# A change to a kernel

A Trainium2 kernel in raw Bass. Each change is traced through the code before it is run; then its result is given, and at the end why.

## The inputs

From the reference program:

~~~python
D_MODEL = 1024
BATCH = 1
SEQ = 512
DEPTH = 1
CHUNK = 64
N_META = 16
Q_BLOCK = 128
HEAD_DIM = 64
ROPE_DIM = HEAD_DIM // 4
ROPE_THETA = 500000.0
SB_HEADS = 8
DSA_HEADS = 8
KV_LATENT = 128
NOPE_DIM = HEAD_DIM - ROPE_DIM
IDX_HEADS = 8
IDX_DIM = 64
TOPK_MAX = 256
N_GROUPS = 4
EXP_PER_GROUP = 8
N_EXPERTS = N_GROUPS * EXP_PER_GROUP
TOP_E = 2
D_EXPERT = 512
EXPERT_BLOCK = 128
NORM_EPS = 1e-6
SB_W = SB_HEADS * HEAD_DIM
DSA_W = DSA_HEADS * HEAD_DIM
SPLITS = (SB_W, SB_W, SB_W, DSA_W, KV_LATENT, ROPE_DIM, IDX_HEADS * IDX_DIM, IDX_DIM, IDX_HEADS, D_MODEL, D_MODEL)
IN_WIDTH = 3 * SB_W + DSA_W + KV_LATENT + ROPE_DIM + IDX_HEADS * IDX_DIM + IDX_DIM + IDX_HEADS + 2 * D_MODEL
D_MIX = D_MODEL
CONV_CH = D_MIX // 2
CONV_GROUPS = 8
CONV_K = 3
N_HEADS = 8
N_KV_HEADS = 2
ATTN_WIDTH = N_HEADS * HEAD_DIM
KV_WIDTH = N_KV_HEADS * HEAD_DIM
IN_WIDTH_2 = 3 * CONV_CH + ATTN_WIDTH + 2 * KV_WIDTH
WINDOW = 128
BLOCK = 128
N_BUCKETS = 32
MAX_DISTANCE = 128
def setup_inputs(seed=0):
    out = dict(first_inputs(seed))
    for name, value in second_inputs(seed + 1).items():
        if name != "x":
            out[name + "_2"] = value
    return out
def setup_inputs(seed=0):
    import zlib
    import numpy as np
    out = dict(_drawn_inputs(seed))
    spreads = {}
    factors = {'b_group': 2.943,
     'b_router': 2.982,
     'q_norm_g_2': 4.786,
     'k_norm_g_2': 4.656,
     'sinks_2': 200.0}
    for name, (base, spread) in spreads.items():
        noise = np.random.default_rng([zlib.crc32(name.encode()), seed]).standard_normal(out[name].shape)
        drawn = base * np.exp(spread * noise) if base else spread * noise
        out[name] = jnp.asarray(drawn.astype(out[name].dtype))
    for name, factor in factors.items():
        out[name] = (out[name] * factor).astype(out[name].dtype)
    return out
~~~

## The kernel

This version passes the check below. Parts that the changes do not touch are left out, as marked.

~~~python
import numpy as np
import concourse.bass as bass
from concourse import mybir
from concourse.alu_op_type import AluOpType as ALU
from contextlib import ExitStack
from functools import partial
F32 = mybir.dt.float32
F32R = mybir.dt.float32r
U32 = mybir.dt.uint32
I32 = mybir.dt.int32
ACT = mybir.ActivationFunctionType
AX = mybir.AxisListType.X
# ... lines 13 to 16 left out
class Steps:
    def __init__(self, sem, by):
        self.sem, self.by, self.n, self.at, self.total = sem, by, 0, {}, None
    def __call__(self, *name):
        self.n += self.by
        if name:
            if self.total is None:
# ... lines 24 to 28 left out
    def __getitem__(self, name):
        name = name if isinstance(name, tuple) else (name,)
        return self.sem, 1 if self.total is None else self.at[name]
    def now(self):
        return self.sem, self.n
    def end(self):
        return self.sem, 1 if self.total is None else self.total
# ... lines 36 to 38 left out
    def then_inc(self, sem, value):
        return self
# ... lines 41 to 45 left out
    def wait_ge(self, sem, value):
        if value > self.seen.get(id(sem), 0):
            self.seen[id(sem)] = value
            if not self.counting:
                self.eng.wait_ge(sem, value)
# ... lines 51 to 86 left out
ARENA = 53200
RING = 4096
O_TEMP = 16384
# ... lines 90 to 101 left out
class Stage:
    def __init__(self, counter, name, engines):
        has = engines.split()
        self.pe = counter(name + "_pe") if "pe" in has else None
        self.ac = counter(name + "_act") if "ac" in has else None
        self.dv = counter(name + "_dve") if "dv" in has else None
        self.po = counter(name + "_pool") if "po" in has else None
    def all(self):
        return [x for x in (self.pe, self.ac, self.dv, self.po) if x is not None]
# ... lines 111 to 113 left out
def build(nc, A, ctx):
    with nc.sbuf_tensor("arena", [128, ARENA], F32) as AR:
        pass
    PS = ctx.enter_context(nc.psum_tensor("psum", [128, 8, 512], F32))
# ... lines 118 to 124 left out
    def alias(off, words):
        if (off, words) not in names:
            with ExitStack() as before:
                if off:
                    before.enter_context(nc.sbuf_tensor(f"before_{off}_{words}", [128, off], F32))
                with nc.sbuf_tensor(f"rounded_{off}_{words}", [128, words], F32R) as r:
# ... lines 131 to 134 left out
    def at(off, n):
        return AR[:, off:off + n]
    def at3(off, a, b):
        return AR[:, off:off + a * b].rearrange("p (a b) -> p a b", a=a)
# ... lines 139 to 193 left out
    xb = nc.dram_tensor("xb", [ROWS, 1024], F32, kind="Internal").ap()
    yb = nc.dram_tensor("yb", [ROWS, 1024], F32, kind="Internal").ap()
    d_in, d_tab, d_zero, d_rot = (dma_counter(x) for x in ("in", "tables", "zero", "rotated"))
    ring = [dma_counter(f"ring{i}") for i in range(9)]
    def fetch(sp, slot, off, src, *name):
        sp.dma_start(out=at(off, src.shape[1] if len(src.shape) == 2 else 4096), in_=src).then_inc(*ring[slot](*name))
    FULL, XONLY = halves(TK), [(0, T)]
    def inputs_sp(sp):
        sp.dma_start(out=XT[:, :, 0:META], in_=A["metaT"].rearrange("(k p) t -> p k t", p=128)).then_inc(*d_in())
        sp.dma_start(out=XT[:, :, META:TK], in_=A["xT"].rearrange("(k p) t -> p k t", p=128)).then_inc(*d_in())
        sp.dma_start(out=CST, in_=A["cst"]).then_inc(*d_in())
        sp.dma_start(out=VEC, in_=A["vec"]).then_inc(*d_in())
        sp.dma_start(out=COS, in_=A["cos"]).then_inc(*d_tab())
        sp.dma_start(out=SIN, in_=A["sin"]).then_inc(*d_tab())
        sp.dma_start(out=WUK, in_=A["wukT"]).then_inc(*d_tab())
        sp.dma_start(out=WUV, in_=A["wuv"]).then_inc(*d_tab())
# ... lines 210 to 214 left out
        sp.dma_start(out=ybt[0:128 * n0, :].rearrange("(n p) c -> p n c", p=128),
                     in_=ZERO.unsqueeze(1).to_broadcast([128, n0, 512])).then_inc(*d_zero())
# ... lines 217 to 219 left out
        sp.dma_start(out=xb.rearrange("r (a c) -> (r a) c", a=2)[0:128 * nz, :].rearrange("(n p) c -> p n c", p=128),
                     in_=ZERO.unsqueeze(1).to_broadcast([128, nz, 512])).then_inc(*d_zero())
# ... lines 222 to 230 left out
    def norm_ac(ac, S, X, c0, n, squares, r):
        nb, last = squares.shape[1], len(halves(n)) - 1
        for k in (0, 2, 4, 6):
            if k >= nb:
                ac.wait_ge(*S.pe["sum", k - nb, last])
# ... lines 236 to 238 left out
    def norm_dv(dv, S, X, c0, n, U, gain, squares, r, bank):
        nb, hs = squares.shape[1], halves(n)
        last = len(hs) - 1
        for k in (1, 3, 5, 7):
            if k >= nb:
                dv.wait_ge(*S.pe["sum", k - nb, last])
            x = X[:, k, c0:c0 + n]
            dv.tensor_tensor(squares[:, k % nb, 0:n], x, x, ALU.mult).then_inc(*S.dv("square", k))
        dv.wait_ge(*S.pe["sum", 7, last])
        for i, (a, w) in enumerate(hs):
            dv.tensor_scalar(r[:, a:a + w], PS[:, bank + i, 0:w], 1.0 / 1024, EPS, ALU.mult, ALU.add).then_inc(
                *(S.dv("mean") if i == last else S.dv()))
# ... lines 251 to 284 left out
    def proj_raw(j):
        if j < 16:
            p = (0, 1, 3, 4)[j // 4]
            return ring2(p)[:, :, 128 * (j % 4):128 * (j % 4) + 128], ring[p % 2]["wp1", p]
        if j == 16:
            return at3(RING, 8, 136)[:, :, 0:128], ring[1]["wp1s"]
        return ring2(0)[:, :, 128 * (j - 17):128 * (j - 17) + 128], ring[0]["wp1", 5]
    def proj_sp(sp):
        for p, free in ((2, P.dv["split", 3]), (3, P.dv["split", 7]), (4, P.pe["vm"])):
            sp.wait_ge(*free)
            fetch(sp, p % 2, (p % 2) * RING, A["wp1"][p], "wp1", p)
        sp.wait_ge(*P.dv["split", 11])
        fetch(sp, 1, RING, A["wp1s"], "wp1s")
        sp.wait_ge(*P.dv["split", 15])
        fetch(sp, 0, 0, A["wp1"][5], "wp1", 5)
        sp.wait_ge(*P.dv["split", 16])
        sp.wait_ge(*P.pe["wi"])
        fetch(sp, 1, RING, A["wada"][1], "wada", 1)
        sp.wait_ge(*P.dv["split", 20])
# ... lines 304 to 311 left out
        sp.dma_start(out=KI[48:64, :], in_=RK[0:16, :]).then_inc(*d_rot())
        sp.dma_start(out=KI[112:128, :], in_=RK[0:16, :]).then_inc(*d_rot())
    def proj_pe(pe):
        bank = [None] * 8
        def claim(*bs):
            for b in bs:
                if bank[b] is not None:
                    pe.wait_ge(*bank[b])
        def project(j, b, hs, base):
            pe.wait_ge(*P.dv["split", j])
# ... lines 322 to 338 left out
        pe.wait_ge(*ring[0]["wp1", 2])
# ... lines 340 to 364 left out
        bank[0] = P.ac["rb raw"]
        project(13, 4, FULL, 0)
        bank[4] = bank[5] = P.ac["kr raw"]
        swapped(P.ac["rb raw"], "rb swapped", [1], 128, XONLY, RB)
        project(14, 2, FULL, 0)
        bank[2] = bank[3] = P.ac["ckt"]
        swapped(P.ac["kr raw"], "kr swapped", [6, 7], 128, FULL, KR)
# ... lines 372 to 382 left out
        bank[6] = P.ac["ri raw"]
# ... lines 384 to 397 left out
        swapped(P.ac["ri raw"], "ri swapped", [7], 128, XONLY, RI)
# ... lines 399 to 409 left out
    def proj_ac(ac):
        made = [0]
        def ahead(j):
            while made[0] < min(j + 3, CHUNKS):
                i = made[0]
                made[0] += 1
                raw, there = proj_raw(i)
# ... lines 417 to 419 left out
                ac.activation(parts(WSP1[i % 3], 8)[:, 0], raw, ACT.Copy).then_inc(*P.ac("split", i))
# ... lines 421 to 446 left out
        ac.activation(RB, PS[:, 0, :], ACT.Copy, scale=0.125).then_inc(*P.ac("rb raw"))
        ahead(13)
        ac.wait_ge(*P.pe["chunk", 13])
        ac.activation(pair(KR), PS[:, 4:6, 0:264], ACT.Copy).then_inc(*P.ac("kr raw"))
# ... lines 451 to 459 left out
        ac.activation(RI, PS[:, 6, :], ACT.Copy).then_inc(*P.ac("ri raw"))
# ... lines 461 to 471 left out
    def proj_dv(dv):
        made = [0]
        def ahead(j):
            while made[0] < min(j + 3, CHUNKS):
                i = made[0]
                made[0] += 1
                raw, there = proj_raw(i)
                v = parts(WSP1[i % 3], 8)
                dv.wait_ge(*there)
                dv.wait_ge(*P.ac["split", i])
                dv.tensor_tensor(v[:, 1], raw, v[:, 0].bitcast(F32), ALU.subtract).then_inc(*P.dv("split", i))
# ... lines 483 to 555 left out
    S = Stage(counter, "stick", "pe ac dv po")
# ... lines 557 to 582 left out
    def stick_pe(pe):
        bank = [None] * 8
        def claim(*bs):
            for b in bs:
                if bank[b] is not None:
# ... lines 588 to 673 left out
    def stick_dv(dv):
        step = [0]
        def ada(count):
            for _ in range(count):
# ... lines 678 to 682 left out
                if k == 0:
                    dv.wait_ge(*ring[c % 4]["wada", c])
# ... lines 685 to 768 left out
    def sparse_pe(pe):
        bank = [None] * 8
        made = [0]
        def claim(*bs):
            for b in bs:
                if bank[b] is not None:
                    pe.wait_ge(*bank[b])
        def gate():
# ... lines 777 to 779 left out
            pe.wait_ge(*ring[(i // 4) % 2]["gates", i // 4])
# ... lines 781 to 845 left out
    def sparse_ac(ac):
# ... lines 847 to 864 left out
        before = None
        for n in range(4):
# ... lines 867 to 870 left out
            for g in range(2):
# ... lines 872 to 876 left out
                for k in range(0, n + 2, 2):
                    m = 128 if k <= n else 16
                    if before is not None:
# ... lines 880 to 892 left out
    def sparse_dv(dv):
# ... lines 894 to 928 left out
        before = None
        for n in range(4):
# ... lines 931 to 938 left out
            for g in range(2):
                for h in range(4):
# ... lines 941 to 943 left out
                    if before is not None:
# ... lines 945 to 968 left out
    def sparse_po(po):
        before = None
        for n in range(4):
            for g in range(2):
                if before is not None:
# ... lines 974 to 991 left out
    def up_raw(j):
        if j < 8:
            x, m = j % 2, j // 2
            return at3(x * RING, 4, 1024)[:, :, 256 * m:256 * m + 256], ring[x]["up", x], 4
        i, c = (j - 8) // 4, j % 4
        return at3(WO[i], 8, 512)[:, :, 128 * c:128 * c + 128], ring[(4, 0)[i]]["wo", i], 8
# ... lines 998 to 1000 left out
        sp.dma_start(out=WGR[:, :, 0:36], in_=A["wgr"].rearrange("p (k e) -> p k e", k=8)).then_inc(*d_rt())
        sp.dma_start(out=BGR, in_=A["bgr"]).then_inc(*d_rt())
        sp.dma_start(out=SNK, in_=A["snk"]).then_inc(*d_rt())
        sp.dma_start(out=RB8[0:32, :], in_=A["relb"]).then_inc(*d_rt())
        sp.dma_start(out=HOT[0:32, :], in_=A["hot"]).then_inc(*d_rt())
        sp.dma_start(out=GFF, in_=A["gffn"]).then_inc(*d_rt())
# ... lines 1007 to 1055 left out
    def up_ac(ac):
        made = [0]
        def ahead(j):
            while made[0] < min(j + 4, 16):
                i = made[0]
                made[0] += 1
                raw, there, kk = up_raw(i)
# ... lines 1063 to 1065 left out
                ac.activation(parts(WSPU[i % 4], kk)[:, 0], raw, ACT.Copy).then_inc(*U.ac("w", i))
# ... lines 1067 to 1088 left out
    def up_dv(dv):
        made = [0]
        def ahead(j):
            while made[0] < min(j + 4, 16):
                i = made[0]
                made[0] += 1
                raw, there, kk = up_raw(i)
# ... lines 1096 to 1098 left out
                dv.tensor_tensor(v[:, 1], raw, v[:, 0].bitcast(F32), ALU.subtract).then_inc(*U.dv("w", i))
# ... lines 1100 to 1192 left out
    def fetch_expert(sp, i):
        s, off = PLACES[i % 9]
        sp.dma_start(out=at(off, 4096), in_=A[MATS[i % 3]][i // 3].rearrange(ROWS_IN[i % 3], p=128)).then_inc(
            *ring[s]("expert", i))
# ... lines 1197 to 1407 left out
    def experts_pe(pe):
        for e in range(-1, 32):
# ... lines 1410 to 1415 left out
            if up < 32:
                for m in range(2):
                    pe.wait_ge(*ring[PLACES[(3 * up + m) % 9][0]]["expert", 3 * up + m])
# ... lines 1419 to 1436 left out
            pe.wait_ge(*ring[PLACES[(3 * e + 2) % 9][0]]["expert", 3 * e + 2])
# ... lines 1438 to 1652 left out
        sp.dma_start(out=rs, in_=RSC).then_inc(*d_bias("rs"))
# ... lines 1654 to 1676 left out
    RSC = AR[0:8, o:o + 384]; o += 384
# ... lines 1678 to 1692 left out
    rs = nc.dram_tensor("rs", [8, 384], F32, kind="Internal").ap()
# ... lines 1694 to 1775 left out
    def mix_raw(j):
        if j < 2:
            return at3(RING, 8, 256)[:, :, 128 * j:128 * j + 128], ring[1]["win2s"]
        if j < 6:
            return at3(0, 8, 512)[:, :, 128 * (j - 2):128 * (j - 2) + 128], ring[0]["win2", 0]
        if j < 18:
            p, c = 1 + (j - 6) // 4, (j - 6) % 4
            return at3((p % 2) * RING, 8, 512)[:, :, 128 * c:128 * c + 128], ring[p % 2]["win2", p]
        p, c = (j - 18) // 4, (j - 18) % 4
        return at3(p * RING, 8, 512)[:, :, 128 * c:128 * c + 128], ring[p]["wout2", p]
    def mix_sp(sp):
        for p, last in ((1, 1), (2, 5), (3, 9)):
            sp.wait_ge(*F.dv["w", last])
            fetch(sp, p % 2, (p % 2) * RING, A["win2"][p], "win2", p)
        for p, last in ((0, 13), (1, 17)):
            sp.wait_ge(*F.dv["w", last])
# ... lines 1792 to 1795 left out
    def splits_ac(ac):
        made = [0]
        def ahead(j):
            while made[0] < min(j, 26):
                i = made[0]
                made[0] += 1
                raw, there = mix_raw(i)
# ... lines 1803 to 1805 left out
                ac.activation(parts(WSPF[i % 4], 8)[:, 0], raw, ACT.Copy).then_inc(*F.ac("w", i))
        return ahead
    def splits_dv(dv):
        made = [0]
        def ahead(j):
            while made[0] < min(j, 26):
                i = made[0]
                made[0] += 1
                raw, there = mix_raw(i)
# ... lines 1815 to 1817 left out
                dv.tensor_tensor(v[:, 1], raw, v[:, 0].bitcast(F32), ALU.subtract).then_inc(*F.dv("w", i))
# ... lines 1819 to 1824 left out
    def mix_pe(pe):
        final_pe(pe)
        before = [None] * 8
        def claim(b):
            if before[b] is not None:
# ... lines 1830 to 1945 left out
        def there(k):
            return F.dv["conv split", k // 2] if k < 4 else F.dv["y split", 3]
# ... lines 1948 to 1953 left out
        before[3] = F.dv["score", 3]
# ... lines 1955 to 1962 left out
        before[0], before[1], before[2], before[6] = F.dv["mean", 3], F.dv["normed", 3], F.dv["normed", 3], F.ac["y square", 3]
# ... lines 1964 to 1981 left out
    def mix_ac(ac):
# ... lines 1983 to 2027 left out
        def normed(r):
            ac.wait_ge(*F.dv["normed", r])
            for y in range(2):
                ac.activation(parts(YZ[y], 2)[:, 0, :, 128 * r:128 * r + 128], YT2[:, 2 * y:2 * y + 2, 128 * r:128 * r + 128],
                              ACT.Copy).then_inc(*F.ac("y split", r, y))
        def conv_split(i):
# ... lines 2034 to 2038 left out
            ac.activation(parts(HCR[i], 2)[:, 0], YC[:, 2 * i:2 * i + 2, :], ACT.Copy).then_inc(*F.ac("conv split", i))
# ... lines 2040 to 2076 left out
    def mix_dv(dv):
# ... lines 2078 to 2143 left out
        def split(r):
            for y in range(2):
                v = parts(YZ[y], 2)[:, :, :, 128 * r:128 * r + 128]
                dv.wait_ge(*F.ac["y split", r, y])
                dv.tensor_tensor(v[:, 1], YT2[:, 2 * y:2 * y + 2, 128 * r:128 * r + 128], v[:, 0].bitcast(F32),
                                 ALU.subtract).then_inc(*(F.dv("y split", r) if y else F.dv()))
        def conv_split(i):
            v = parts(HCR[i], 2)
            dv.wait_ge(*F.ac["conv split", i])
            dv.tensor_tensor(v[:, 1], YC[:, 2 * i:2 * i + 2, :], v[:, 0].bitcast(F32), ALU.subtract).then_inc(
                *F.dv("conv split", i))
        dv.wait_ge(*d_bias.end())
        for i in range(12):
# ... lines 2157 to 2179 left out
                normed(SCALES[i])
            if i in TURNED:
                turned(TURNED[i])
            if i in SCALES:
                split(SCALES[i])
            if i in SCORE:
                score(SCORE[i])
            if i in MEANS:
                means(MEANS[i])
            if i == 10:
                conv_split(0)
        ahead(22)
        normed(2)
        split(2)
        means(3)
        normed(3)
        split(3)
        conv_split(1)
        for i in range(8):
            ahead(22 + i)
            dv.wait_ge(*F.pe["chunk", 18 + i])
            dv.scalar_tensor_tensor(X[:, i, :], PS[:, OUT_BANK[i], :], MOD[:, 16 + i:17 + i], X[:, i, :], ALU.mult,
                                    ALU.add).then_inc(*F.dv("x", i))
        wait_all(dv, F)
    def mix_po(po):
        wait_all(po, F)
    N3, K = Stage(counter, "norm3", "pe ac dv"), Stage(counter, "keys", "pe ac dv")
    d_keys, d_xs, d_hl, d_hrest, d_xl = (dma_counter(x) for x in ("keys", "xs", "hl", "hrest", "xl"))
    H2 = at3(OW, 8, T)
    KEYS = at3(O_TEMP + 1536, 16, 128)
# ... lines 2210 to 2216 stand in the diff
    SS = [at3(o + 512 * i, 4, 128) for i in range(2)]; o += 1024
    TM = at3(o, 4, 128); o += 512
    OG = [O_TEMP, 0]
    assert o <= 2 * O_TEMP
    o = 2 * O_TEMP
    SV = at(o, 1024).rearrange("p (n h k) -> p n h k", n=4, h=16); o += 1024
    SI = at(o, 1024).rearrange("p (n h k) -> p n h k", n=4, h=16); o += 1024
    SF = at(o, 1024).rearrange("p (n h k) -> p n h k", n=4, h=16); o += 1024
    CU, CV = at3(o, 4, 64), at3(o + 256, 4, 64); o += 512
    EQ = [at(o + 2048 * i, 2048).rearrange("p (h k i) -> p h k i", h=8, k=16) for i in range(2)]; o += 4096
    O_IT = o
    IT = [at(o + 512 * i, 512) for i in range(3)]; o += 1536
    TV, TI = (at(o + 512 * i, 512).rearrange("p (n h k) -> p n h k", n=4, h=8) for i in range(2)); o += 1024
    PX = at3(o, 8, 16); o += 128
    PI = [at3(o + 128 * i, 8, 16) for i in range(4)]; o += 512
    NA, NW = at(o, 512), at(o + 512, 512); o += 1024
    IAB = [at(o + 128 * i, 128) for i in range(2)]; o += 256
    SMX = at(o, 8); o += 8
    assert o <= O_CST, o
    NB = 4
    o = 52624
    PXS = at(o, 128); o += 128
    IDX = at(o, 128); o += 128
    IDXT = at(o, 128); o += 128
    PXS2 = at(o, SMALL_T); o += SMALL_T
    IDX2 = at(o, SMALL_T); o += SMALL_T
    IDXT2 = at(o, SMALL_T); o += SMALL_T
    assert o <= ARENA
    NUM2 = at(OW + 4096, 128)
    NUMF = at(OW + 4352, 128)
# ... lines 2247 to 2258 left out
    es = nc.dram_tensor("es", [128, 8 * DT], F32, kind="Internal").ap()
# ... lines 2260 to 2279 left out
        sp.dma_start(out=KEYS, in_=A["keysT"]).then_inc(*d_keys())
# ... lines 2281 to 2283 left out
        sp.dma_start(out=xs, in_=X).then_inc(*d_xs("xs"))
        sp.dma_start(out=hs, in_=H2).then_inc(*d_xs("hs"))
# ... lines 2286 to 2294 left out
        sp.dma_start(out=es[:, 0:6 * DT], in_=at(RING + 2048, 6 * DT)).then_inc(*d_es())
        sp.wait_ge(*Y.ac["out", 7])
        sp.dma_start(out=es[:, 6 * DT:8 * DT], in_=at(0, 2 * DT)).then_inc(*d_es())
    def keys_pe(pe):
# ... lines 2299 to 2311 left out
        for c in range(16):
            i, f = c // 4, c % 4
            pe.wait_ge(*ring[WQ[i]]["wq", i])
# ... lines 2315 to 2374 left out
    def keys_dv(dv):
        def own():
            dv.wait_ge(*K.dv.now())
        def sums(h):
# ... lines 2379 to 2381 left out
            for a0, a1, w, c in ((1, 4, 8, 16), (4, 8, 4, 40)):
                m = a1 - a0
                dv.tensor_tensor(CU[:, :, c:c + m * w].rearrange("p n (a b) -> p n a b", a=m),
                                 va[:, :, a0:a1].unsqueeze(3).to_broadcast([128, 4, m, w]),
# ... lines 2386 to 2417 left out
            mine = [(SS[c % 2][:, n, :], TM[:, n, :], SV[:, n, c, :], SI[:, n, c, :]) for n in range(4)]
            top16(mine + cands, "best", c)
        top16(sums(7), "best", 16)
        own()
        dv.tensor_copy(SF, SI.bitcast(U32)).then_inc(*K.dv("index"))
        wait_all(dv, K)
    def keys_po(po):
        for y in range(4):
            po.wait_ge(*Y.ac["rows", y])
            v = first_rows(y)
            po.tensor_tensor(v[:, 1], H2[:, 2 * y:2 * y + 2, 0:DT], v[:, 0].bitcast(F32), ALU.subtract).then_inc(*Y.po("rows", y))
        for u in range(8):
            po.wait_ge(*Y.ac["upper", u])
            po.tensor_tensor(FUL[u][:, :], at(FU[u] + 1024, 1024), FUH[u][:, :].bitcast(F32), ALU.subtract).then_inc(
                *Y.po("lower", u))
        wait_all(po, K)
        po.wait_ge(*d_xs["hs"])
    G = Stage(counter, "gather", "pe ac dv po")
    d_gd = [[dma_counter(f"gd{i}{j}") for j in range(4)] for i in range(2)]
    d_small = dma_counter("small")
    d_first = dma_counter("first")
    SPL = [alias(2048 * i, 2048) for i in range(5)]
    o = 10240 + 2048
    late = [o + 2 * DT * i for i in range(4)]; o += 8 * DT
    rows = [o]; o += 1024
    assert o <= 16384
    late = [O_TEMP + 2 * DT * i for i in range(3)] + late
    assert late[2] + 2 * DT <= O_TEMP + 2048
    rows += [O_TEMP + 2048 + 1024 * i for i in range(6)]
# ... lines 2447 to 2453 stand in the diff
    assert o <= 2 * O_TEMP
    o = 2 * O_TEMP
    HSR = [alias(o + 4 * DT * i, 4 * DT) for i in range(4)]; o += 16 * DT
    early += [o, o + 2 * DT]; o += 4 * DT
    ZS, WT = at(o, 128), at(o + 128, 128); o += 256
    Z2, WT2 = at(o, SMALL_T), at(o + SMALL_T, SMALL_T); o += 2 * SMALL_T
    early += [o]; o += 2 * DT
    assert o <= O_IT
    FB = late[3]
    assert late[6] == FB + 6 * DT
    GGR = [alias(x, 2 * DT) for x in early + late[3:6] + late[0:1] + late[6:7] + late[1:3]]
    o = OW
    GE = [at(o + DT * i, DT) for i in range(3)]; o += 3 * DT
    H2T = at(o, 1024); o += 1024
    H2T2 = at(o, 1024); o += 1024
    QUARTER_OF = [0, 0, 0, 1, 1, 2, 2, 3, 3]
    ROWS_OF = [at(x, 1024) for x in [o, o + 1024] + rows]
    H2S = at3(o, 8, 512 - DT)
    assert o + 2048 <= 52624
    LEAD = 3
    QUADS_OF = (32, 32, 16)
# ... lines 2475 to 2480 stand in the diff
        return n, q4 - CHOICE[n]
    def tile_of(q4):
# ... lines 2483 to 2489 stand in the diff
        return 2 if q4 % 4 == 2 else 1
    PARTS = ((0, 0), (0, 4), (1, 0), (1, 4))
    def own_indices(n, s, h):
        v = SF[:, n].rearrange("p (h s) k -> p h s k", s=2)
        return v[:, h:h + 4, s, :].unsqueeze(2).to_broadcast([128, 4, 16, 16])
    def gather_pe(pe):
        def turn(n):
            pe.wait_ge(*(G.dv["pair", n, 1, 4] if n < 2 else G.dv["number", n]))
            if n:
                pe.wait_ge(*G.dv["it", n - 1])
            for s in range(3 if n < 3 else 0):
                src = IAB[s] if s < 2 else PX.rearrange("p h k -> p (h k)")
                ins = pe.transpose(PS[:, 7, 128 * s:128 * s + 128], src, IDENT)
            if n > 1:
                ins = pe.transpose(PS[:, 7, 384:512], NUMF, IDENT)
            ins.then_inc(*G.pe("turn", n))
        turn(0)
        pe.wait_ge(*Y.ac["out", 7])
        for m in range(3):
            for x4 in range(QUADS_OF[m]):
                q4 = FIRST[m] + x4
                i, b = q4 % NB, q4 % 6
                pe.wait_ge(*G.dv["hot", q4])
                pe.wait_ge(*G.po["hot", q4])
                pe.wait_ge(*G.ac["hot", q4])
                if q4 > 5:
                    pe.wait_ge(*G.ac["g", q4 - 6])
                for x in range(4):
                    ins = pe.matmul(PS[:, b, 128 * x:128 * x + 128], BH[i][:, x, :], AH[i][:, x, :], True, True)
                ins.then_inc(*G.pe("g", q4))
                n, step = chosen_in(q4)
                if step == TURN:
                    turn(n)
    def gather_ac(ac):
        def exps(n):
            ac.wait_ge(*G.dv["px", n])
            ac.activation(PX, PX, ACT.Exp).then_inc(*G.ac("px", n))
        def one_hots(q4):
            i, t0, m = q4 % NB, 4 * q4, tile_of(q4)
            ac.wait_ge(*G.dv["it", m])
            if q4 >= NB:
                ac.wait_ge(*G.pe["g", q4 - NB])
            t = t0 + 3
            ac.activation(AH[i][:, 3, :], IO, ACT.Abs, bias=NA[:, t:t + 1]).then_inc(*G.ac())
            ac.wait_ge(*G.ac.now())
            ac.activation(AH[i][:, 3, :], AH[i][:, 3, :], ACT.Relu, scale=NW[:, t:t + 1], bias=IT[2][:, t:t + 1]).then_inc(
                *G.ac("hot", q4))
        exps(0)
        for u in range(4, 8):
            out_first(ac, u)
        for q4 in range(LEAD):
            one_hots(q4)
        for m in range(3):
            for x4 in range(QUADS_OF[m]):
                q4 = FIRST[m] + x4
                if q4 + LEAD < QUADS:
                    one_hots(q4 + LEAD)
                if x4 == 0 and m == 1:
                    ac.wait_ge(*d_es.end())
                if x4 == 0 and m > 1:
# ... lines 2550 to 2557 stand in the diff
                if q4 == ROWS_AT:
                    ac.wait_ge(*d_hl["h"])
                    ac.wait_ge(*G.dv["number", 3])
                    for y in range(4):
                        ac.activation(hs_parts(y)[:, 0], H2R[:, 2 * y:2 * y + 2, :], ACT.Copy).then_inc(*G.ac("h", y))
    def gather_dv(dv):
        io = PS[:, 6, 0:128]
        io16 = io[:, 0:16].unsqueeze(1).unsqueeze(1).to_broadcast([128, 4, 16, 16])
        def own():
            dv.wait_ge(*G.dv.now())
        def choice(n):
            ti = TI[:, n].bitcast(U32)
            own()
            dv.tensor_tensor(PX, TV[:, n], TV[:, n, :, 0:1].to_broadcast([128, 8, 16]), ALU.subtract).then_inc(*G.dv("px", n))
            own()
            dv.tensor_scalar(PI[3].bitcast(U32), ti, 3, None, ALU.logical_shift_right).then_inc(*G.dv())
            dv.tensor_scalar(PI[1].bitcast(U32), ti, 2, None, ALU.logical_shift_right).then_inc(*G.dv())
            yield
            own()
            dv.tensor_copy(PI[0], PI[3].bitcast(U32)).then_inc(*G.dv())
            dv.tensor_copy(PI[1], PI[1].bitcast(U32)).then_inc(*G.dv())
            dv.tensor_copy(PI[2], ti).then_inc(*G.dv())
            yield
            own()
            dv.tensor_scalar(PI[0], PI[0], -1.0, 0.0, ALU.add, ALU.max).then_inc(*G.dv())
            own()
            dv.scalar_tensor_tensor(PI[0], PI[1], -6.0, PI[0], ALU.add, ALU.max).then_inc(*G.dv())
            yield
            own()
# ... lines 2587 to 2638 left out
            if n < 3:
                t0, w = 128 * n, 4 * QUADS_OF[n]
                for s in range(3):
                    dv.tensor_copy(IT[s][:, t0:t0 + w], PS[:, 7, 128 * s:128 * s + w]).then_inc(*G.dv())
# ... lines 2643 to 2646 left out
            else:
                own()
                dv.tensor_scalar(NA[:, t0:t0 + w], PS[:, 7, 0:w], -1.0, None, ALU.mult).then_inc(*G.dv())
                dv.tensor_scalar(NW[:, t0:t0 + w], PS[:, 7, 256:256 + w], -1.0, None, ALU.mult).then_inc(*G.dv("it", n))
            yield
        def one_hots(q4):
            i, t0, m = q4 % NB, 4 * q4, tile_of(q4)
# ... lines 2654 to 2656 left out
            dv.tensor_tensor(BH[i], io.unsqueeze(1).to_broadcast([128, 4, 128]),
                             IT[1][:, t0:t0 + 4].unsqueeze(2).to_broadcast([128, 4, 128]), ALU.is_equal).then_inc(*G.dv())
            for x in range(by_vector(q4)):
                dv.tensor_scalar(AH[i][:, x, :], io, IT[0][:, t0 + x:t0 + x + 1], IT[2][:, t0 + x:t0 + x + 1],
# ... lines 2661 to 2665 left out
        for q4 in range(LEAD):
            one_hots(q4)
        for m in range(3):
            for x4 in range(QUADS_OF[m]):
                q4 = FIRST[m] + x4
                if q4 + LEAD < QUADS:
# ... lines 2672 to 2683 left out
    def gather_po(po):
# ... lines 2685 to 2687 left out
        def one_hots(q4):
            i, t0, m = q4 % NB, 4 * q4, tile_of(q4)
# ... lines 2690 to 2692 left out
            for x in range(by_vector(q4), 3):
                po.tensor_scalar(AH[i][:, x, :], IO, IT[0][:, t0 + x:t0 + x + 1], IT[2][:, t0 + x:t0 + x + 1],
# ... lines 2695 to 2697 left out
        for q4 in range(LEAD):
            one_hots(q4)
        for m in range(3):
            for x4 in range(QUADS_OF[m]):
                q4 = FIRST[m] + x4
                if q4 + LEAD < QUADS:
# ... lines 2704 to 2707 left out
    E = Stage(counter, "dense", "pe ac dv")
    d_out = dma_counter("out")
    d_rows = [dma_counter(f"rows{i}") for i in range(len(ROWS_OF))]
    AHEAD = 3
    UNITS = []
    for g in range(16):
        UNITS += [("u", g + 1, a) for a in range(2) if g < 15]
        UNITS += [("v", g, k) for k in range(8)]
        UNITS += [("u", g + 1, a) for a in range(2, 8) if g < 15]
    FEW, ALL_DOTS, FEW_ROUNDS, ROUNDS = SMALL_T, SMALL_T + 128, SMALL_T // 4, SMALL_T // 4 + 32
    DOTS = {}
    for k in range(ALL_DOTS):
        DOTS.setdefault(3 + 49 * k // 64 if k < FEW else 52 + 121 * (k - FEW) // 128, []).append(k)
    WEIGHTS = {52: 0, 173: 1}
    ROUND = {58 + 7 * r: r for r in range(FEW_ROUNDS)}
    ROUND.update({177 + 35 * r // 16: FEW_ROUNDS + r for r in range(32)})
    FOLD = {173: 0, len(UNITS) - 1: 1}
    ROWS_IN_TURN = []
    for j in range(len(UNITS)):
        ROWS_IN_TURN += [("dot", k, 0) for k in DOTS.get(j, [])]
        if j in ROUND:
            ROWS_IN_TURN += [("round", ROUND[j], c) for c in range(4)]
    ROW_NO = {x: i for i, x in enumerate(ROWS_IN_TURN)}
    def nth(n):
        return 1 + n // 8, n % 8
    def unit(kind, g, a):
        return UNITS.index((kind, g, a))
    def rows_of(*x):
        i = ROW_NO[x]
        return ROWS_OF[i % len(ROWS_OF)], d_rows[i % len(ROWS_OF)]["row", i]
    def raw_piece(sp, c):
# ... lines 2739 to 2751 stand in the diff
        for q in range(4):
            sp.wait_ge(*d_gd[0][q]["g", 0])
# ... lines 2754 to 2759 stand in the diff
            sp.dma_start(out=PXS2[64 * c:64 * c + 64, :], in_=PX2[64:128, 64 * c:64 * c + 64]).then_inc(*d_small())
# ... lines 2761 to 2793 stand in the diff
        write(2, 2)
        piece(5)
        write(2, 3)
        for c in range(6, len(UNITS) // 2):
            piece(c)
        sp.wait_ge(*E.dv["fold", 1, 7])
        for k in range(8):
            sp.wait_ge(*E.dv["x", 15, k])
            sp.dma_start(out=A["out"].rearrange("(k p) t -> p k t", p=128)[:, k, :], in_=X[:, k, :]).then_inc(*d_out())
        sp.wait_ge(*d_out.end())
    def gg_of(g, a):
        return GGR[(8 * g + a) % 11][:, :].rearrange("p (s t) -> p s t", s=2)
    def dense_po(po):
        po.wait_ge(*G.dv["it", 3])
        wait_all(po, G)
        po.wait_ge(*d_small.end())
        po.wait_ge(*E.pe["rows"])
        for i, (kind, k, c) in enumerate(ROWS_IN_TURN):
            if i < len(ROWS_OF) and QUARTER_OF[i]:
                po.wait_ge(*d_gd[0][QUARTER_OF[i]]["g", 2])
            if i >= len(ROWS_OF):
                was, before, _ = ROWS_IN_TURN[i - len(ROWS_OF)]
                po.wait_ge(*(E.dv["dot", before] if was == "dot" else E.pe["round", before]))
            if kind == "dot":
                src, column = A["u_rows"], IDX2[:, k:k + 1] if k < FEW else IDX[:, k - FEW:k - FEW + 1]
            else:
                few = k < FEW_ROUNDS
                t = FEW_ROUNDS * c + k if few else 32 * c + k - FEW_ROUNDS
                src, column = A["v_rows"], (IDXT2 if few else IDXT)[:, t:t + 1]
            po.indirect_dma_start(out=ROWS_OF[i % len(ROWS_OF)], out_offset=None, in_=src,
                                  in_offset=bass.IndirectOffsetOnAxis(ap=column.bitcast(U32), axis=0)).then_inc(
                *d_rows[i % len(ROWS_OF)]("row", i))
    def dense_pe(pe):
        def gather_round(r):
            pe.wait_ge(*E.dv["w32", r])
            if r == FEW_ROUNDS:
                pe.wait_ge(*E.dv["fold", 0, 7])
            for c in range(4):
                pe.wait_ge(*rows_of("round", r, c)[1])
            for half in range(2):
                for c in range(4):
                    ins = pe.matmul(PS[32 * c:32 * c + 32, 6 + half, :], W32[r % 4][:, c, :],
                                    rows_of("round", r, c)[0][:, 512 * half:512 * half + 512], r in (0, FEW_ROUNDS),
                                    r in (FEW_ROUNDS - 1, ROUNDS - 1))
            ins.then_inc(*E.pe("round", r))
        def rows_of_hidden():
            pe.wait_ge(*E.dv["twice"])
            for k in range(8):
                ins = pe.transpose(PS[:, 4 + k // 4, 128 * (k % 4):128 * (k % 4) + 128], H2T[:, 128 * k:128 * k + 128], IDENT)
            ins.then_inc(*E.pe("few rows"))
            for k in range(8):
                ins = pe.transpose(PS[:, 6 + k // 4, 128 * (k % 4):128 * (k % 4) + 128], H2S[:, k, FEW:FEW + 128], IDENT)
            ins.then_inc(*E.pe("rows"))
        def fold(i):
            pe.wait_ge(*E.ac["sum", i])
            for k in range(8):
# ... lines 2850 to 2861 stand in the diff
                b = nu % 3
                if nu > 2:
                    pe.wait_ge(*E.ac[("gelu",) + nth(nu - 3)])
                nu += 1
                w = SPL[j % 5][:, :].rearrange("p (s k b) -> p s k b", s=2, k=8)
                for k in range(8):
                    hv = hs_parts(k // 2)[:, :, k % 2, :]
                    for i, (x, y) in enumerate(THREE):
                        ins = pe.matmul(PS[:, b, 0:DT], w[:, x, k, :], hv[:, y, :], k == 0 and i == 0, k == 7 and i == 2)
            else:
                b = 3 + nv % 3
                if nv > 2:
                    pe.wait_ge(*E.dv["x", (nv - 3) // 8, (nv - 3) % 8])
                elif nv:
                    pe.wait_ge(*E.ac["few rows"])
                nv += 1
                w = SPL[j % 5][:, :].rearrange("p (s a d) -> p s a d", s=2, a=8)
                for x in range(8):
                    pe.wait_ge(*E.dv["gg", g, x])
                    gg = gg_of(g, x)
                    for i, (y, z) in enumerate(THREE):
                        ins = pe.matmul(PS[:, b, 0:DT], w[:, y, x, :], gg[:, z, :], x == 0 and i == 0, x == 7 and i == 2)
            ins.then_inc(*E.pe("done", j))
            if j - 2 in WEIGHTS:
                i = WEIGHTS[j - 2]
                pe.wait_ge(*E.dv["w", i])
                if i:
                    pe.wait_ge(*E.dv["fold", 0, 7])
                    ins = pe.transpose(PS[:, 6, 0:128], ZS, IDENT)
                else:
                    pe.wait_ge(*E.ac["rows"])
                    for c in range(2):
                        ins = pe.matmul(PS[64 * c:64 * c + 64, 6, 0:FEW], Z2, IDENT[:, 64 * c:64 * c + 64], True, True)
                ins.then_inc(*E.pe("wt", i))
            if j in ROUND:
# ... lines 2897 to 2914 stand in the diff
        product(1)
        split(2)
        for a in range(8):
            ac.wait_ge(*E.dv["weighted", 0, a])
            if a in (4, 5, 6):
                ac.wait_ge(*E.dv["gg", 0, 2 * a - 7])
            if a == 7:
                ac.wait_ge(*d_gd[0][0]["g", 2])
            ac.activation(gg_of(0, a)[:, 0, :], at(FB + DT * a, DT), ACT.Copy).then_inc(*E.ac("gg", 0, a))
            if a < 6:
                product(a + 2)
        nu = 0
# ... lines 2927 to 2933 stand in the diff
                ac.activation(H2T.rearrange("p (a b) -> p a b", a=2), PS[:, 6:8, :], ACT.Copy).then_inc(*E.ac("rows"))
            if kind == "u":
                e = GE[nu % 3]
                ac.wait_ge(*E.pe["done", j])
                if nu > 2:
                    ac.wait_ge(*E.dv[("gg",) + nth(nu - 3)])
                ac.activation(e, PS[:, nu % 3, 0:DT], ACT.Gelu_apprx_tanh).then_inc(*E.ac("gelu", g, a))
                ac.wait_ge(*E.dv["weighted", g, a])
                if a > 1:
                    ac.wait_ge(*E.pe["done", unit("v", g - 1, 7)])
                elif g > 1:
                    ac.wait_ge(*E.pe["done", unit("v", g - 2, 7)])
                else:
                    ac.wait_ge(*E.dv["gg", 0, 7])
                ac.activation(gg_of(g, a)[:, 0, :], e, ACT.Copy).then_inc(*E.ac("gg", g, a))
                nu += 1
            if j in WEIGHTS:
                i = WEIGHTS[j]
                ac.wait_ge(*E.dv["dot", ALL_DOTS - 1 if i else FEW - 1])
                ac.activation(ZS if i else Z2, ZS if i else Z2, ACT.Gelu_apprx_tanh).then_inc(*E.ac("z", i))
            if j + 2 in FOLD:
                i = FOLD[j + 2]
                ac.wait_ge(*E.pe["round", ROUNDS - 1 if i else FEW_ROUNDS - 1])
                ac.wait_ge(*E.dv["dot", ALL_DOTS - 1 if i else FEW - 1])
                ac.activation((H2T if i else H2T2).rearrange("p (a b) -> p a b", a=2), PS[:, 6:8, :], ACT.Copy).then_inc(
                    *E.ac("sum", i))
    def dense_dv(dv):
        def split(j):
            s = SPL[j % 5]
            dv.wait_ge(*E.ac["split", j])
# ... lines 2964 to 2976 stand in the diff
        split(2)
        for a in range(8):
            gg = gg_of(0, a)
            dv.wait_ge(*E.ac["gg", 0, a])
            dv.tensor_tensor(gg[:, 1, :], at(FB + DT * a, DT), gg[:, 0, :].bitcast(F32), ALU.subtract).then_inc(*E.dv("gg", 0, a))
            if a < 6:
                product(a + 2)
            if a == 4:
                dv.wait_ge(*d_hrest["rest"])
                dv.tensor_copy(H2T.rearrange("p (k c t) -> p k c t", k=8, c=2),
                               H2S[:, :, 0:FEW].unsqueeze(2).to_broadcast([128, 8, 2, FEW])).then_inc(*E.dv("twice"))
        nu = nv = 0
        for j, (kind, g, a) in enumerate(UNITS):
            if j + AHEAD < len(UNITS):
# ... lines 2991 to 3000 stand in the diff
                nu += 1
            else:
                dv.wait_ge(*d_xl["x"])
                dv.wait_ge(*E.pe["done", j])
                dv.scalar_tensor_tensor(X[:, a, 0:DT], PS[:, 3 + nv % 3, 0:DT], MOD[:, 40 + a:41 + a],
                                        X[:, a, 0:DT], ALU.mult, ALU.add).then_inc(*E.dv("x", g, a))
                nv += 1
            for k in DOTS.get(j, []):
                row, there = rows_of("dot", k, 0)
                dv.wait_ge(*E.ac["few rows" if k < FEW else "rows"])
                dv.wait_ge(*there)
                dv.tensor_tensor_reduce(row, row, H2T2 if k < FEW else H2T, 1.0, 0.0, ALU.mult, ALU.add,
                                        Z2[:, k:k + 1] if k < FEW else ZS[:, k - FEW:k - FEW + 1]).then_inc(*E.dv("dot", k))
            if j in WEIGHTS:
                i = WEIGHTS[j]
                dv.wait_ge(*E.ac["z", i])
                if i:
                    dv.tensor_tensor(ZS, ZS, PXS, ALU.mult).then_inc(*E.dv("w", 1))
                else:
                    dv.wait_ge(*d_small.end())
                    dv.tensor_tensor(Z2, Z2, PXS2, ALU.mult).then_inc(*E.dv("w", 0))
            if j - 2 in WEIGHTS:
                i = WEIGHTS[j - 2]
                dv.wait_ge(*E.pe["wt", i])
                dv.tensor_copy(WT if i else WT2, PS[:, 6, 0:128 if i else FEW]).then_inc(*E.dv("wt", i))
            if j + 2 in ROUND:
                r = ROUND[j + 2]
                few = r < FEW_ROUNDS
                dv.wait_ge(*E.dv["wt", 0 if few else 1])
# ... lines 3030 to 3159 left out
def kernel(**inputs):
# ... lines 3161 to 3165 left out
    for name, a in arrays.items():
        args[name] = nc.dram_tensor(name, a.shape, mybir.dt.from_np(a.dtype), kind="ExternalInput").ap()
    args["out"] = nc.dram_tensor("out", (1024, 512), F32, kind="ExternalOutput").ap()
# ... lines 3169 to 3171 left out
~~~

## The check

Each version is built for the chip and then run in the instruction-level simulator with its race detector on. The run must end, and the outputs must be finite and agree with the reference within bounds. A version can fail by a data race, a semaphore race, a deadlock, NaN or inf, wrong values, a read of memory that it has not written, or a refusal by the build. The simulator fills memory that was never written with NaN and refuses most reads of bytes that still belong to an earlier tile. The race detector takes semaphore waits and drains, with what follows from them, as order. Queue order serves between TensorE's matmuls and transposes, except in the row-tile case below; on another engine it does not order a compute instruction's write after an earlier compute instruction's read, whatever the distance. It also counts as data races, when nothing orders them, two engines on one PSUM bank and 32-partition quadrant, reads included; two matmuls from different row tiles of one tiling mode into one bank and quadrant; and two Pool instructions in which different Q7 cores both read or both write the same 16 partitions, the cores being counted from each operand's start partition. A wait on an engine's compute instruction covers its earlier compute instructions. Most reads of SBUF or PSUM bytes last written under another tensor's name are refused, padding included.

## Change 1, to the kernel above

~~~diff
--- before.py
+++ after.py
@@ -2210,7 +2210,7 @@
     xs = nc.dram_tensor("xs", [128, 8, 512], F32, kind="Internal").ap()
     hs = nc.dram_tensor("hs", [128, 8, 512], F32, kind="Internal").ap()
     DT, SMALL_T = 320, 64
-    gd = nc.dram_tensor("gd", [128, 128, DT], F32, kind="Internal").ap()
+    gd = nc.dram_tensor("gd", [128, 32, DT, 4], F32, kind="Internal").ap()
     o = O_TEMP + 1536
     o += 2048
     QP = [at3(o + 2048 * i, 4, T) for i in range(2)]; o += 4096
@@ -2447,7 +2447,7 @@
     o = O_TEMP + 128 * SMALL_T
     assert rows[-1] + 1024 == o
     H2R = at3(o, 8, DT)
-    GSL = [o + 2 * DT * i for i in range(4)]; o += 8 * DT
+    GSL = [o + 4 * DT * i for i in range(2)]; o += 8 * DT
     RAW = [o, o + 2048, 10240]; o += 4096
     early = [o]; o += 2 * DT
     W32 = [at3(o + 128 * i, 4, 32) for i in range(4)]; o += 512
@@ -2475,6 +2475,7 @@
     FIRST = (0, 32, 64, 80)
     QUADS = 80
     CHOICE = {1: 0, 2: 32, 3: 54}
+    EARLY_SPLIT = QUADS - 4
     EXPS, PICK, TURN, ROWS_AT = 0, (9, 10, 11, 12), 20, 75
     def chosen_in(q4):
         n = max(n for n in CHOICE if CHOICE[n] <= q4)
@@ -2483,7 +2484,7 @@
         return min(q4 // 32, 2)
     def g_of(m):
         w = 4 * QUADS_OF[m]
-        return AR[:, OG[m % 2]:OG[m % 2] + 128 * w].rearrange("p (a t) -> p a t", a=128)
+        return AR[:, OG[m % 2]:OG[m % 2] + 128 * w].rearrange("p (a t r) -> p a t r", a=32, r=4)
     def hs_parts(y):
         return HSR[y][:, :].rearrange("p (s k t) -> p s k t", s=2, k=2)
     def by_vector(q4):
@@ -2550,8 +2551,10 @@
                     for q in range(4):
                         ac.wait_ge(*d_gd[m % 2][q]["g", m - 2])
                 ac.wait_ge(*G.pe["g", q4])
-                ac.activation(g_of(m)[:, :, 4 * x4:4 * x4 + 4], PS[:, q4 % 6, :].rearrange("p (x a) -> p a x", x=4),
+                ac.activation(g_of(m)[:, :, 4 * x4:4 * x4 + 4, :], PS[:, q4 % 6, :].rearrange("p (x a r) -> p a x r", x=4, r=4),
                               ACT.Copy).then_inc(*G.ac("g", q4))
+                if q4 == EARLY_SPLIT:
+                    split_act(ac, 0)
                 n, step = chosen_in(q4)
                 if step == EXPS:
                     exps(n)
@@ -2739,13 +2742,16 @@
         kind, g, a = UNITS[2 * c]
         sp.dma_start(out=at(RAW[c % 3], 2048), in_=A["uT" if kind == "u" else "v"][4 * g + a // 2]).then_inc(*ring[c % 3]("raw", c))
     def g_piece(sp, p):
-        sp.dma_start(out=at3(GSL[p % 4], 2, DT), in_=gd[:, 2 * p:2 * p + 2, :]).then_inc(*ring[3 + p % 4]("g", p))
+        sp.dma_start(out=at(GSL[p % 2], 4 * DT), in_=gd[:, p].rearrange("p t r -> p (t r)")).then_inc(*ring[3 + p % 2]("g", p))
+    def g_slice(g, a):
+        return at(GSL[a // 4], 4 * DT).rearrange("p (t r) -> p t r", r=4)[:, :, a % 4]
     def dense_sp(sp):
-        def write(m, q):
-            w = 4 * QUADS_OF[m]
-            a0 = 8 if m == 2 and q == 0 else 32 * q
-            sp.dma_start(out=gd[:, a0:32 * q + 32, 128 * m:128 * m + w], in_=g_of(m)[:, a0:32 * q + 32, :]).then_inc(
-                *d_gd[m % 2][q]("g", m))
+        def write(m, q, t0=0, n=None):
+            n = 4 * QUADS_OF[m] if n is None else n
+            a0 = 2 if m == 2 and q == 0 else 8 * q
+            last = t0 + n == 4 * QUADS_OF[m]
+            sp.dma_start(out=gd[:, a0:8 * q + 8, 128 * m + t0:128 * m + t0 + n, :], in_=g_of(m)[:, a0:8 * q + 8, t0:t0 + n, :]).then_inc(
+                *(d_gd[m % 2][q]("g", m) if last else d_gd[m % 2][q]()))
         sp.wait_ge(*G.ac["g", 31])
         for q in range(4):
             write(0, q)
@@ -2754,6 +2760,9 @@
         sp.dma_start(out=H2R, in_=hs[:, :, 0:DT]).then_inc(*d_hl("h"))
         raw_piece(sp, 0)
         raw_piece(sp, 1)
+        sp.wait_ge(*G.ac["g", 47])
+        for q in range(4):
+            write(1, q, 0, 64)
         sp.wait_ge(*G.dv["px2"])
         sp.wait_ge(*G.dv["idx", 2])
         for c in range(2):
@@ -2761,33 +2770,32 @@
             sp.dma_start(out=IDX2[64 * c:64 * c + 64, :], in_=NUM2[64:128, 64 * c:64 * c + 64]).then_inc(*d_small())
         sp.wait_ge(*G.ac["g", 63])
         for q in range(4):
-            write(1, q)
+            write(1, q, 64, 64)
         sp.wait_ge(*d_gd[1][2]["g", 1])
         raw_piece(sp, 2)
         sp.wait_ge(*d_gd[1][3]["g", 1])
         sp.wait_ge(*d_es.end())
         sp.dma_start(out=at(FB, 8 * DT), in_=es).then_inc(*d_first())
         sp.wait_ge(*d_gd[1][0]["g", 1])
-        sp.wait_ge(*G.dv["h", 3])
-        for p in range(4):
-            sp.dma_start(out=at3(GSL[p], 2, DT)[:, :, 0:256], in_=gd[:, 2 * p:2 * p + 2, 0:256]).then_inc(*ring[3 + p]("g", p))
+        for p in range(2):
+            sp.dma_start(out=at3(GSL[p], DT, 4)[:, 0:256, :], in_=gd[:, p, 0:256, :]).then_inc(*ring[3 + p]("g", p))
         wait_all(sp, G)
+        write(2, 0)
         sp.wait_ge(*d_small.end())
         sp.dma_start(out=H2S, in_=hs[:, :, DT:512]).then_inc(*d_hrest("rest"))
-        write(2, 0)
         sp.dma_start(out=X, in_=xs).then_inc(*d_xl("x"))
         def piece(c):
             sp.wait_ge(*E.dv["split", 2 * (c - 3) + 1])
+            kind, g, a = UNITS[2 * c - 4]
+            if kind == "u" and a % 4 == 0 and (g, a) != (1, 0):
+                p = 2 * g + a // 4
+                sp.wait_ge(*E.dv["weighted", g - 1, a + 3])
+                sp.wait_ge(*d_gd[0][p // 8]["g", 2])
+                g_piece(sp, p)
             raw_piece(sp, c)
-            kind, g, a = UNITS[2 * c]
-            p = 4 * g + a // 2
-            if kind == "u" and p > 3:
-                sp.wait_ge(*E.dv["weighted", (p - 4) // 4, 2 * (p % 4) + 1])
-                sp.wait_ge(*d_gd[0][p // 16]["g", 2])
-                g_piece(sp, p)
-        sp.wait_ge(*E.dv["weighted", 0, 1])
+        sp.wait_ge(*E.dv["weighted", 0, 3])
         sp.wait_ge(*d_gd[0][0]["g", 2])
-        g_piece(sp, 4)
+        g_piece(sp, 2)
         piece(3)
         write(2, 1)
         piece(4)
@@ -2850,12 +2858,13 @@
                 ins = pe.transpose(PS[:, 6 + k // 4, 128 * (k % 4):128 * (k % 4) + 128],
                                    (H2T if i else H2T2)[:, 128 * k:128 * k + 128], IDENT)
             ins.then_inc(*E.pe("fold", i))
-        for q4 in range(QUADS - 7, QUADS):
-            pe.wait_ge(*G.ac["g", q4])
+        pe.wait_ge(*G.ac["g", QUADS - 2])
         pe.wait_ge(*G.dv["h", 3])
         nu = nv = 0
         for j, (kind, g, a) in enumerate(UNITS):
             pe.wait_ge(*E.dv["split", j])
+            if j == 1:
+                pe.wait_ge(*G.ac["g", QUADS - 1])
             if j == 2:
                 rows_of_hidden()
             if kind == "u":
@@ -2897,18 +2906,19 @@
                 gather_round(ROUND[j])
             if j in FOLD:
                 fold(FOLD[j])
+    def split_act(ac, j):
+        if j >= 5:
+            ac.wait_ge(*E.pe["done", j - 5])
+        else:
+            ac.wait_ge(*G.dv["h", 3])
+            ac.wait_ge(*d_gd[1][j // 2]["g", 1])
+        ac.wait_ge(*ring[(j // 2) % 3]["raw", j // 2])
+        ac.activation(SPL[j % 5][:, 0:1024], at(RAW[(j // 2) % 3] + 1024 * (j % 2), 1024), ACT.Copy).then_inc(*E.ac("split", j))
     def dense_ac(ac):
         def split(j):
-            if j >= 5:
-                ac.wait_ge(*E.pe["done", j - 5])
-            else:
-                ac.wait_ge(*G.dv["h", 3])
-                ac.wait_ge(*d_gd[1][j // 2]["g", 1])
-            ac.wait_ge(*ring[(j // 2) % 3]["raw", j // 2])
-            ac.activation(SPL[j % 5][:, 0:1024], at(RAW[(j // 2) % 3] + 1024 * (j % 2), 1024), ACT.Copy).then_inc(*E.ac("split", j))
+            split_act(ac, j)
         def product(a):
             ac.activation(at(FB + DT * a, DT), at(FB + DT * a, DT), ACT.Gelu_apprx_tanh).then_inc(*E.ac("gelu", 0, a))
-        split(0)
         split(1)
         ac.wait_ge(*d_first.end())
         product(0)
@@ -2927,7 +2937,7 @@
         for j, (kind, g, a) in enumerate(UNITS):
             if j + AHEAD < len(UNITS):
                 split(j + AHEAD)
-            if j == 2:
+            if j == 0:
                 ac.wait_ge(*E.pe["few rows"])
                 ac.activation(H2T2.rearrange("p (a b) -> p a b", a=2), PS[:, 4:6, :], ACT.Copy).then_inc(*E.ac("few rows"))
                 ac.wait_ge(*E.pe["rows"])
@@ -2964,13 +2974,13 @@
             dv.tensor_tensor(s[:, 1024:2048], at(RAW[(j // 2) % 3] + 1024 * (j % 2), 1024), s[:, 0:1024].bitcast(F32),
                              ALU.subtract).then_inc(*E.dv("split", j))
         def product(a):
-            e, p = at(FB + DT * a, DT), a // 2
+            e, p = at(FB + DT * a, DT), a // 4
             dv.wait_ge(*E.ac["gelu", 0, a])
-            dv.tensor_tensor(e[:, 256:DT], e[:, 256:DT], g_of(2)[:, a, :], ALU.mult).then_inc(*E.dv())
+            dv.tensor_tensor(e[:, 256:DT], e[:, 256:DT], g_of(2)[:, p, :, a % 4], ALU.mult).then_inc(*E.dv())
             dv.wait_ge(*ring[3 + p]["g", p])
-            dv.tensor_tensor(e[:, 0:256], e[:, 0:256], at(GSL[p] + DT * (a % 2), 256), ALU.mult).then_inc(*E.dv("weighted", 0, a))
+            dv.tensor_tensor(e[:, 0:256], e[:, 0:256], g_slice(0, a)[:, 0:256], ALU.mult).then_inc(*E.dv("weighted", 0, a))
+        split(0)
         wait_all(dv, G)
-        split(0)
         split(1)
         product(0)
         product(1)
@@ -2991,10 +3001,10 @@
                 split(j + AHEAD)
             if kind == "u":
                 e = GE[nu % 3]
-                p = 4 * g + a // 2
+                p = 2 * g + a // 4
                 dv.wait_ge(*E.ac["gelu", g, a])
-                dv.wait_ge(*ring[3 + p % 4]["g", p])
-                dv.tensor_tensor(e, e, at(GSL[p % 4] + DT * (a % 2), DT), ALU.mult).then_inc(*E.dv("weighted", g, a))
+                dv.wait_ge(*ring[3 + p % 2]["g", p])
+                dv.tensor_tensor(e, e, g_slice(g, a), ALU.mult).then_inc(*E.dv("weighted", g, a))
                 gg = gg_of(g, a)
                 dv.wait_ge(*E.ac["gg", g, a])
                 dv.tensor_tensor(gg[:, 1, :], e, gg[:, 0, :].bitcast(F32), ALU.subtract).then_inc(*E.dv("gg", g, a))
~~~

### Trace

1. Hunks in order.
 - `gd` becomes [128, 32, DT, 4], the same word count.
 - `GSL` becomes two slots of 1280 words instead of four of 640.
 - `EARLY_SPLIT` = 76; `g_of` becomes [p, 32, t, 4].
 - `gather_ac` copies PSUM in the new order and runs `split_act(ac, 0)` at quad 76.
 - `g_piece`, `g_slice` and `write` use the new layout; tile 1 goes out in two halves on `d_gd[1][q]`.
 - SP drops a wait on `G.dv["h", 3]`, moves `write(2, 0)` up, and re-times g pieces on `ring[3]` and `ring[4]`.
 - PE waits for g 78 at entry and g 79 at unit 1.
 - AC's row copies move from j == 2 to j == 0.
 - DV runs `split(0)` before `wait_all(dv, G)`; its products use the new slices.

2. Layout. `"p (x a r) -> p a x r"` with x=4, r=4 gives a=32, so old column a becomes (a//4, a%4). The PSUM operand is partition plus steps 4, 128, 1; the output is [32, 4, 4] with the last two dims adjacent. Three free dims on ScalarE, fp32, reading PSUM: legal. Readers use `g_of(2)[:, p, :, a % 4]` with p = a//4 and `g_slice` with `a % 4`, which match. Tile 2 has w=64, so 32·64·4 = 8192 words, up to O_TEMP+8192, where `H2R` starts.

3. `write`. For m=0: n=128, `last` true, 16 on each `d_gd[0][q]`. For m=1: the first half ends at 64, not 128, so it increments without a name; the second gives "g",1 at 32. For m=2: n=64, `last` true, 32 on `d_gd[0][q]`. Can 32 on `d_gd[1][q]` be met with one half outstanding? Each DMA adds 16, as the Trainium skill's DMA page states, and only two use that semaphore before the wait, so 32 needs both. No wait names 16 on it. The first half follows g 47, which is quads 32 to 47, t 0..63: complete. AC meanwhile writes t 64..127, disjoint elements.

4. Early split. It waits on `G.dv["h", 3]`, `d_gd[1][0]` and raw 0, then writes words 0..1023. Each a-row of tile 1 is 512 words, so q=0 covers 0..4095; SPL 0 and 1 lie in q 0, 2 and 3 in q 1, 4 in q 2, matching `j // 2`. Both halves have left before the write.
 Can AC hang here? AC's h copies were at quad 75. At quad 76 `one_hots(79)` precedes the split, so all AC one-hots are issued. PE's g 79 needs only AC's g 73, and DV's last one-hots follow PE's g 75. SP needs g 63, px2 and idx 2; the last exponentials are at quad 54 and the last turn at 74. The printed lines show nothing needed from AC after quad 76. DV's "h" lines are left out; they consume AC's h from quad 75.

5. DV's `split(0)` before `wait_all`. It writes words 1024..2047, in the same q 0, after `E.ac["split", 0]`, from which the DMA completion follows. RAW[0] follows through the same wait. Both engines use the SPL alias, so the name is unchanged.

6. PE entry. Unit 0 writes bank 0, last read at quad 78 (78 % 6 = 0), and the wait is g 78. Unit 1 writes bank 1, last read at quad 79, and it waits for that. Banks 4 and 5 come at j == 2, later. `hs_parts` is covered by `G.dv["h", 3]`. Unit 0 touches no bank AC still reads.

7. Removed SP wait. Does GSL overlap anything "h" reads? `H2R` spans O_TEMP+8192..10752 and GSL 10752..13312, so no. The older owner there is g_of(0), and SP waited for all four `d_gd[0][q]["g", 0]` before. The DRAM rows p = 0, 1, t 0..255 come from q 0 of tiles 0 and 1, both waited for. Only t 0..255 is loaded, and `product` reads `g_slice(0, a)[:, 0:256]`, so nothing unwritten is read. Columns 256..319 come from `g_of(2)`, after `wait_all(dv, G)`.

8. G pieces. UNITS has u(g,0) at 16(g-1) and u(g,4) at 16(g-1)+12.
 - p=2 goes out after weighted (0,3), slot 0, whose users were a 0..3.
 - c=8: index 12, u(1,4), p=3, slot 1, waits weighted (0,7); needed by DV at j=12, while the piece waits for split 11, issued at j=8.
 - c=10: index 16, u(2,0), p=4, waits weighted (1,3), index 11, and split 15, issued at j=12; needed at 16.
 - c=120: index 236, u(15,4), p=31, `p // 8` = 3; c runs to 123, so every piece is issued.
 Does the g wait ahead of `raw_piece` stall a split DV needs first? Raw 10 is first needed by split 20 at j=17, after weighted (1,3). No cycle. The `d_gd[1][1]` completion follows for p≥8 from splits 2 and 3.

9. Start of the dense loop. SP needs weighted (0,3) before piece(3); DV reaches it in the prologue at a=1, with raw 0 and 1 only. Piece(3) carries split 6, needed at j=3. The prologue's wait on `d_hrest` is met because H2S is issued before. `write(2, 0)` still follows `wait_all(sp, G)`, and its rows 2..7 do not meet the pending loads of rows 0 and 1.

10. AC at j == 0 waits on `E.pe["few rows"]`. PE gets there with splits 0 to 2 and "twice", all from DV's prologue; units 0 and 1 need no gelu since nu ≤ 2. Then "rows" follows at once. So no circle. The copies read banks 4 to 7 while PE's unit 2 writes bank 3, and unit 3 waits for `E.ac["few rows"]`. H2T is overwritten only after PE's transposes of it.

11. Overlays of g_of(2). Quarter 1 is words 2048..4095, as QUARTER_OF assumes. gg (0,7) at O_TEMP..+640 waits for weighted (0,7), after all DV reads of rows 0 and 1, and for `d_gd[0][0]["g", 2]`, which covers rows 2 on.

12. Weighing. No fault was found. The riskiest new access is AC's write of SPL[0] inside the gather, over tile 1; `ac.wait_ge(*d_gd[1][j // 2]["g", 1])` at 32 closes it. What remains uncertain is the unprinted DV order around "h" and the counters' set-up. The forecast is a pass.

Verdict before the run: it passes the check (chance of passing: 80 in 100).

### Result

The version failed with a data race.

~~~text
RaceCondition: Single-core race (core 0)
READ(arena) without proper synchronization with prior op WRITE(arena) that updates d_ring3 to 240, but this READ only waited on d_ring3 >= 224. The prior op is SDMA packets on HWDGE queue of SP (qSPDynamicHW) engines 0,1,2,3,4,5,6,7,8,9,10,11,12,13,14,15 (#203 on engine 0).
Prior Instruction I-709 :  SP DMACopy wait:S[d_gd10]>=32 out=[dt.float32@arena_set+24576:[[53200, 128], [1, 1024]]] in=[dt.float32@gd_set:[[40960, 128], [1, 1024]]] queue=qSPDynamicHW mode=Copy oob_is_err=True cce_op=AluOpType.bypass single_packet=False ant_dge_precooked=True  update:S[d_ring3]+=16
Current Instruction I-16473 : ACT Activation wait:S[gather_dve]>=298 out=[dt.float32r@rounded_32768_1280_set:[[1280, 128], [1, 640]]] in=[dt.float32@arena_set+24576:[[53200, 128], [1, 640]], 0, 1, 0] func=ActivationFunctionType.Copy  update:S[gather_act]++1
~~~

## Trying a fix

ACT's I-16473 copies 640 words from arena word 24576 into `rounded_32768_1280`: the y = 0 copy of `H2R` at quad 75. SP's I-709 writes 1024 words there from `gd`: the first load into `GSL[0]`, bringing `d_ring3` to 240. `o = O_TEMP + 128 * SMALL_T` is 24576, `H2R = at3(o, 8, DT)` does not advance `o`, and `GSL` starts from the same `o`. Both span 24576 to 27136; step 7 placed `GSL` one span too high. The change deleted `sp.wait_ge(*G.dv["h", 3])`, leaving `d_gd10` >= 32 before the load, so nothing orders it after the reads of `H2R`. Both slot loads must follow those reads. Restoring that wait covers both; moving `GSL` would need 2560 more words, and only 384 remain below 32768. Later `g_piece` calls follow it in SP's order.

~~~diff
--- before.py
+++ after.py
@@ -2778,4 +2778,5 @@
         sp.dma_start(out=at(FB, 8 * DT), in_=es).then_inc(*d_first())
         sp.wait_ge(*d_gd[1][0]["g", 1])
+        sp.wait_ge(*G.dv["h", 3])
         for p in range(2):
             sp.dma_start(out=at3(GSL[p], DT, 4)[:, 0:256, :], in_=gd[:, p, 0:256, :]).then_inc(*ring[3 + p]("g", p))
~~~

DV's "h" 3 likely follows AC's copies and DV's own reads of `H2R`, so both loads into `GSL` come after every reader. No circle arises: AC's quad 75 and its early split need the `H2R` load, raw 0 and tile 1's writes, all issued by SP before the wait. No count or space changes. The remaining risk is a hidden second fault, in the half writes of tile 1 or the split run inside the gather; neither shows one on recounting. Chance of passing: 86 in 100.

The patched version passed the check.

The patched version passed, so restoring `sp.wait_ge(*G.dv["h", 3])` removes the race and shows no second fault. It was not run on a chip. It cures the fault by holding both slot loads behind the hidden rows' reads; that "h" 3 follows every reader was marked as likely, since DV's lines are left out. It gives up only the earlier start of these loads.

## Why change 1 failed

The rule is that a DMA may overwrite hand-placed words that compute instructions of other engines read only after a wait that follows every one of those reads. The Trainium skill's DMA page puts any semaphore wait on the issuing sequencer, before dispatch, so SP itself has to wait. Before the change `GSL` also started at `H2R`'s base, and the removed wait protected it. A chip could be harmed: the code lets the load replace hidden rows before they are copied.

The trace in hindsight. Step 7 asked the right question and closed it with a wrong address: "`H2R` spans O_TEMP+8192..10752 and GSL 10752..13312, so no." The printed line `H2R = at3(o, 8, DT)` carries no `o +=`, while the `GSL` line ends in `o += 8 * DT`.

With the right base, p = 0 covers 24576 to 25599 and p = 1 covers 25856 to 26879, all inside `H2R`. The waits that SP kept allow the loads after quad 63, while the readers run at `if q4 == ROWS_AT`, quad 75. The patched version puts back the wait between them.

Step 12 therefore ranked the `SPL[0]` write as the riskiest access instead of this overlay. Step 7's point that the DRAM rows were written before being loaded stands.

To carry over. When a change removes a wait ahead of a DMA into a hand-placed arena, recompute the target's base from the running offset, noting any line that takes `at3(o, ...)` without advancing `o`, and check every reader of the buffer that shares it.
